# A change to a kernel

A Trainium2 kernel in raw Bass. Each change is traced through the code before it is run; then its result is given, and at the end why.

## The inputs

From the reference program:

~~~python
D_MODEL = 1024
BATCH = 1
SEQ = 256
DEPTH = 4
DEC_BATCH = 8
DEC_SEQ = 4
PAST_LEN = 1024
PAGE_SIZE = 128
N_MIXERS = 3
N_NSA = (DEPTH + 2) // 3
N_RWKV = (DEPTH + 1) // 3
N_HGRN = DEPTH // 3
D_FF = 4 * D_MODEL
D_PLE = 256
NORM_EPS = 1e-6
ROPE_THETA = 10000.0
NEG_INF = -1e30
NSA_HEADS = 16
NSA_KV_HEADS = 4
NSA_HEAD_DIM = D_MODEL // NSA_HEADS
NSA_GROUP = NSA_HEADS // NSA_KV_HEADS
NSA_KV_WIDTH = NSA_KV_HEADS * NSA_HEAD_DIM
NSA_IN_WIDTH = NSA_HEADS * NSA_HEAD_DIM + 6 * NSA_KV_WIDTH + 3 * NSA_HEADS
CMP_BLOCK = 32
CMP_HIDDEN = 4 * NSA_HEAD_DIM
SEL_BLOCK = 64
N_SELECT = 16
WINDOW = 512
NSA_Q_BLOCK = 16
FORCE_SCORE = 1e4
RWKV_HEAD_DIM = 64
RWKV_HEADS = D_MODEL // RWKV_HEAD_DIM
DECAY_LORA = 64
AAA_LORA = 64
GATE_LORA = 160
LNX_EPS = 64e-5
HGRN_EXPAND = 128
HGRN_HEADS = D_MODEL // HGRN_EXPAND
HGRN_HEAD_DIM = D_MODEL // HGRN_HEADS
HGRN_CHUNK = 32
kernel_name = 'hybrid_nsa_rwkv7_hgrn2_step'
~~~

The reference program's inputs, by name, type and shape:

~~~text
x_prompt: float32 [1, 256, 1024]
x_sample: float32 [8, 4, 1024]
cache_cmp: float32 [2, 80, 128, 2, 4, 64]
cache_slc: float32 [2, 80, 128, 2, 4, 64]
cache_win: float32 [2, 8, 512, 2, 4, 64]
state_rwkv_shift: float32 [1, 8, 1024]
state_rwkv_wkv: float32 [1, 8, 16, 64, 64]
state_hgrn: float32 [1, 8, 8, 128, 128]
page_table: int32 [8, 8]
p_prompt: float32 [4, 1, 256, 256]
p_sample: float32 [4, 8, 4, 256]
norm_mix: float32 [4, 1024]
norm_ffn: float32 [4, 1024]
w_up: float32 [4, 1024, 4096]
w_down: float32 [4, 4096, 1024]
w_ple: float32 [4, 256, 1024]
w_ple_gate: float32 [4, 1024, 1024]
nsa_w_in: float32 [2, 1024, 2608]
nsa_g_q: float32 [2, 64]
nsa_g_ks: float32 [2, 64]
nsa_g_kw: float32 [2, 64]
nsa_g_kc: float32 [2, 64]
nsa_cmp_pe: float32 [2, 2, 32, 64]
nsa_cmp_w1: float32 [2, 2, 2048, 256]
nsa_cmp_w2: float32 [2, 2, 256, 64]
nsa_w_out: float32 [2, 1024, 1024]
rwkv_mu: float32 [1, 6, 1024]
rwkv_w_r: float32 [1, 1024, 1024]
rwkv_w_k: float32 [1, 1024, 1024]
rwkv_w_v: float32 [1, 1024, 1024]
rwkv_w_o: float32 [1, 1024, 1024]
rwkv_w0: float32 [1, 1024]
rwkv_w1: float32 [1, 1024, 64]
rwkv_w2: float32 [1, 64, 1024]
rwkv_a0: float32 [1, 1024]
rwkv_a1: float32 [1, 1024, 64]
rwkv_a2: float32 [1, 64, 1024]
rwkv_g1: float32 [1, 1024, 160]
rwkv_g2: float32 [1, 160, 1024]
rwkv_k_k: float32 [1, 1024]
rwkv_k_a: float32 [1, 1024]
rwkv_r_k: float32 [1, 16, 64]
rwkv_lnx_w: float32 [1, 1024]
rwkv_lnx_b: float32 [1, 1024]
hgrn_w_in: float32 [1, 1024, 4096]
hgrn_gn: float32 [1, 128]
hgrn_w_o: float32 [1, 1024, 1024]
hgrn_lower_bounds: float32 [4, 1024]
~~~

## The kernel

This version passes the check below. Parts that the changes do not touch are left out, as marked.

~~~python
from contextlib import ExitStack, contextmanager
import numpy as np
import concourse.bass as bass
from concourse import mybir
F32 = mybir.dt.float32
F32R = mybir.dt.float32r
I32 = mybir.dt.int32
ALU = mybir.AluOpType
ACT = mybir.ActivationFunctionType
AX = mybir.AxisListType
P = 128
D = 1024
KT = D // P
SEQ = 256
DB, DT = 8, 4
NS = DB * DT
N = SEQ + NS
CH = 128
# ... lines 19 to 24 left out
HD = 64
NH = D // HD
KVH = 4
GQ = NH // KVH
PAST = 1024
PAGE = 128
NPG = PAST // PAGE
CB = 32
NCP = SEQ // CB
NCS = PAST // CB
CMPH = 256
# ... lines 36 to 43 left out
HB = 64
HLEVELS = 6
def shape_constants():
# ... lines 47 to 84 left out
    for ch in range(NCH):
# ... lines 86 to 108 left out
    slot = p // NCP
    c["slotmask"] = (slot[:, None] == np.arange(NH)[None, :]) * 1.0
    return {k: np.ascontiguousarray(v, dtype=np.float32) for k, v in c.items()}
def half_masks(c):
    return np.stack([c[n][:, :HB] + c[n][:, HB:] for n in ["ident"] + [f"lvl{lv}" for lv in range(HLEVELS)]], 1)
def columns(table):
    at, out = 0, {}
# ... lines 116 to 144 left out
class Steps:
    def __init__(self, eng, own):
        self.eng, self.own, self.n = eng, own, {}
    def __call__(self, ins, sem=None):
        sem = self.own if sem is None else sem
        self.n[id(sem)] = self.n.get(id(sem), 0) + 1
        ins.then_inc(sem, 1)
        self.eng.wait_ge(sem, self.n[id(sem)])
        return ins
NAMES = iter(range(10000))
@contextmanager
def Phase(nc, names):
    tag = next(NAMES)
    sems = {n: nc.alloc_semaphore(f"{n}_{tag}") for n in names.split()}
    with nc.Block(no_gpsimd_drain=True) as block:
        yield {"block": block, **sems}
    nc.clear_and_free_semaphores(list(sems.values()))
    nc.all_engine_barrier(sem_only=True)
def scratch(nc, name, shape, dt=F32):
    return nc.sbuf_tensor(f"{name}_{next(NAMES)}", shape, dt)
@contextmanager
def split_buffers(nc):
    with scratch(nc, "uh", [P, KT, N], F32R) as uh, scratch(nc, "ul", [P, KT, N], F32R) as ul, \
            scratch(nc, "parts", [P, NHIGH, 2, QW], F32R) as parts:
        yield uh, ul, parts
class Chip:
    def __init__(self, nc, dram, ctx):
        self.nc, self.dram = nc, dram
        sb = lambda name, shape: ctx.enter_context(nc.sbuf_tensor(name, shape, F32))
        self.h = sb("h", [P, KT, N])
        self.u = sb("u", [P, KT, N])
        self.ring = sb("ring", [P, SLOTS, QW])
        self.par = sb("par", [P, NPAR])
        self.cols, self.ncols = columns(shape_constants())
        self.const = sb("const", [P, self.ncols])
        self.bank = [ctx.enter_context(nc.psum_tensor(f"bank{b}", [P, 512], F32)) for b in range(8)]
        self.loaded = [ctx.enter_context(nc.semaphore(f"loaded{j}")) for j in range(SLOTS)]
# ... lines 182 to 187 stand in the diff
        return self.const[0:rows, at:at + w]
    def p(self, name, j=0, w=None):
        at, full = PARAMS[name]
        return self.par[:, at + j:at + j + (full if w is None else w)]
def load_quarter(ch, sp, q):
    if q < len(PLAN):
        w = PLAN[q][1]
        sp.dma_start(ch.ring[:, q % SLOTS, 0:w], ch.dram["wts"][q, :, 0:w]).then_inc(ch.loaded[q % SLOTS], 16)
# ... lines 196 to 201 left out
def ring(ch, q, w=QW):
    return ch.ring[:, q % SLOTS, 0:w]
def act_high(ch, act, first, t, hl, used, made):
# ... lines 205 to 208 left out
    act.activation(hl[:, t % depth, 0, :], ring(ch, first + t), ACT.Copy).then_inc(made, 1)
def dve_low(ch, dve, first, t, hl, made, split):
    at = t % hl.shape[1]
    dve.wait_ge(made, t + 1)
    dve.tensor_tensor(hl[:, at, 1, :], ring(ch, first + t), hl[:, at, 0, :].bitcast(F32), ALU.subtract).then_inc(split, 1)
# ... lines 214 to 218 left out
        mm = pe.matmul(out, wl, src_h(k), start=False, stop=(stop and k == 7))
    return mm
NORM = " squared summed mean rooted inverted normed cut_high cut_low"
def norm_squares(s, act, src, sq):
    for k in range(KT):
        act.activation(sq[:, k, :], src[:, k, :], ACT.Square).then_inc(s["squared"], 1)
# ... lines 225 to 227 left out
def norm_high(s, act, out, high):
    for k in range(KT):
        act.wait_ge(s["normed"], k + 1)
        act.activation(high[:, k, :], out[:, k, :], ACT.Copy).then_inc(s["cut_high"], 1)
# ... lines 232 to 234 left out
        mm = pe.matmul(ch.bank[0][:, 0:N], ch.c("ones"), sq[:, k, :], start=(k == 0), stop=(k == KT - 1))
# ... lines 236 to 239 left out
def norm_scale(ch, s, dve, src, out, r, gain):
# ... lines 241 to 243 left out
    for k in range(KT):
        if gain is None:
            ins = dve.tensor_tensor(out[:, k, :], src[:, k, :], r[:, :], ALU.mult)
        else:
            ins = dve.scalar_tensor_tensor(out[:, k, :], src[:, k, :], ch.p(gain, k, 1), r[:, :], ALU.mult, ALU.mult)
        ins.then_inc(s["normed"], 1)
# ... lines 250 to 253 left out
def first_highs(ch, s, act, first, hl, used, high_made, sq, rms, high):
    norm_squares(s, act, ch.h, sq)
    act_high(ch, act, first, 0, hl, used, high_made)
    norm_root(s, act, rms)
    norm_high(s, act, ch.u, high)
    for t in range(1, NHIGH):
        act_high(ch, act, first, t, hl, used, high_made)
# ... lines 261 to 267 left out
def norm_phase(ch, src, out, gain=None, parts=None):
# ... lines 269 to 291 left out
def tail_phase(ch, i):
# ... lines 293 to 296 left out
    with scratch(nc, "hidden_high", [P, DFF // P, N], F32R) as hh, scratch(nc, "hidden_low", [P, DFF // P, N], F32R) as hl, \
# ... lines 298 to 301 left out
        src, pw = ch.u, ch.u
# ... lines 303 to 312 left out
        with Phase(nc, "p_loaded p_high p_low src_high src_low high_made split used ple_done pw_copied evicted cut_high cut_low "
                       "squared summed_up total_done mean rooted inverted hidden hidden_low gated mixed added") as s:
            @s["block"].sync
            def _(sp):
                sp.dma_start(pT[:, :, :], ch.dram["ple"][i]).then_inc(s["p_loaded"], 16)
                refill(ch, sp, first, TAIL, s["split"])
            @s["block"].tensor
            def _(pe):
                bank = lambda e: ch.bank[e % STREAM_BANKS][:, 0:N]
                def room(e):
# ... lines 323 to 330 left out
                for n in range(OUT, PLE):
                    pe.wait_ge(s["split"], n + 1)
# ... lines 333 to 378 left out
            def _(act):
# ... lines 380 to 387 left out
                def cut(norm, t):
                    act.wait_ge(s["evicted"], (0, 40)[norm] + t + 1)
                    if norm:
                        act.activation(uh[:, t, :], ch.h[:, t, :], ACT.Copy).then_inc(s["cut_high"], 1)
                    else:
                        act.activation(uh[:, t, :], ch.h[:, t, :], ACT.Copy, scale=ch.p(gain, t, 1)).then_inc(s["cut_high"], 1)
                    if t == 0:
                        if norm:
                            act.wait_ge(s["total_done"], 1)
                        act.activation(total[:, :], ch.h[:, t, :], ACT.Square).then_inc(s["squared"], 1)
                    else:
                        if t >= 3:
                            act.wait_ge(s["summed_up"], (KT - 1) * norm + t - 2)
                        act.activation(sq[:, t % 2, :], ch.h[:, t, :], ACT.Square).then_inc(s["squared"], 1)
# ... lines 402 to 446 left out
            def _(dve):
                def low(n):
                    dve.wait_ge(s["high_made"], n + 1)
                    dve.tensor_tensor(parts[:, n % NHIGH, 1, :], ring(ch, first + n), parts[:, n % NHIGH, 0, :].bitcast(F32), ALU.subtract).then_inc(s["split"], 1)
# ... lines 451 to 453 left out
                def cut(norm, t):
                    dve.wait_ge(s["cut_high"], KT * norm + t + 1)
                    high = uh[:, t, :].bitcast(F32)
                    if norm:
                        dve.tensor_tensor(ul[:, t, :], ch.h[:, t, :], high, ALU.subtract).then_inc(s["cut_low"], 1)
                    else:
                        dve.scalar_tensor_tensor(ul[:, t, :], ch.h[:, t, :], ch.p(gain, t, 1), high, ALU.mult, ALU.subtract).then_inc(s["cut_low"], 1)
                    if t:
                        dve.wait_ge(s["squared"], KT * norm + t + 1)
                        dve.wait_ge(s["summed_up"], (KT - 1) * norm + t - 1)
                        dve.tensor_tensor(total[:, :], total[:, :], sq[:, t % 2, :], ALU.add).then_inc(s["summed_up"], 1)
# ... lines 465 to 536 left out
def hgrn_mixer(ch, i):
    nc, dram = ch.nc, ch.dram
    first = FIRST[f"h_in{i}"]
    with ExitStack() as ctx:
# ... lines 541 to 561 left out
                act.sem_inc(s["room"], 8)
# ... lines 563 to 612 left out
        with Phase(nc, "dve pool cleared logged scanned later earlier exped q_factors k_factors products picked") as s:
# ... lines 614 to 665 left out
            def _(pool):
# ... lines 667 to 671 left out
                def exponents(lv):
                    for t0, cnt, at in groups(lv):
                        half = 1 << lv
                        _, early, anchor = pairs(b, t0, cnt, half)
                        out = t2[:, :, at:at + cnt // 2].rearrange("p h (m f) -> p h m f", f=half)
                        pool.tensor_tensor(out, anchor.broadcast_to(tuple(early.shape)), early, ALU.subtract).then_inc(s["earlier"], 1)
# ... lines 678 to 731 left out
        with Phase(nc, "turned emptied") as s:
            jobs = [(src, dst, c, half) for src, dst in ((KD, ktok), (v, vtok)) for c in range(3) for half in range(2)]
            @s["block"].tensor
            def _(pe):
                for n, (src, dst, c, half) in enumerate(jobs):
                    if n >= 8:
                        pe.wait_ge(s["emptied"], n - 7)
                    rows = CH if c < 2 else NS
# ... lines 740 to 744 left out
            def _(act):
                for n, (src, dst, c, half) in enumerate(jobs):
                    rows = CH if c < 2 else NS
# ... lines 748 to 885 left out
def half_inverse(nc, ch, half, G, Lm, X, XT, T1, Lc):
# ... lines 887 to 889 left out
    rows = [slice(HB * b, HB * b + HB) for b in range(2)]
# ... lines 891 to 972 left out
def rwkv_mixer(ch, i):
    nc, dram = ch.nc, ch.dram
    first = FIRST[f"rkv{i}"]
    with ExitStack() as ctx:
# ... lines 977 to 985 left out
        with scratch(nc, "xh", [P, 2, KT, N], F32R) as xh, scratch(nc, "xl", [P, 2, KT, N], F32R) as xl, \
# ... lines 987 to 1000 left out
            def _(dve):
# ... lines 1002 to 1012 left out
                def cut(n, t):
                    dve.wait_ge(s["x_high"], 8 * n + t + 1)
                    x = (x1, x2)[n % 2][:, t, :]
                    dve.tensor_tensor(xl[:, n % 2, t, :], x, xh[:, n % 2, t, :].bitcast(F32), ALU.subtract).then_inc(s["x_low"], 1)
# ... lines 1017 to 1069 left out
            def _(act):
                act.sem_inc(s["room"], 8)
# ... lines 1072 to 1089 left out
                for n, dst in enumerate((w, a, g)):
                    for t in range(KT):
                        tt = 28 + 8 * n + t
                        act.wait_ge(s["done"], tt + 1)
                        src = ch.bank[tt % 8][:, 0:N]
# ... lines 1095 to 1169 left out
        for c in range(3):
            decode = c == 2
            T = NS if decode else CH
# ... lines 1173 to 1176 left out
            ident = ch.c("ident", T)[:, 0:T]
            head = lambda h: (h // 2, slice(HD * (h % 2), HD * (h % 2) + HD))
            if decode:
# ... lines 1180 to 1182 left out
                WY = Lm[0:2 * NS, :, :].rearrange("p a b -> p (a b)")
            with Phase(nc, "dve zeroed turned emptied paired masked loaded stored") as s:
# ... lines 1185 to 1195 left out
                def _(pe):
                    for n in range(6):
                        src, half = (a, k, v)[n // 2], n % 2
# ... lines 1199 to 1226 left out
                def _(dve):
# ... lines 1228 to 1230 left out
                    if decode:
# ... lines 1232 to 1234 left out
                        for h in range(NH):
                            m = h // 2
                            at = (m % 4) * 4 * T
                            src = ch.bank[2 * (h % 2) + m // 4][0:T, at:at + 4 * T].rearrange("p (j m t) -> p j m t", j=2, m=2)
# ... lines 1239 to 1313 left out
            par = lambda x, q: x[0:T, :].rearrange("p (m two d) -> p two m d", two=2, d=HD)[:, q, :, :]
            with Phase(nc, "dve wide_done gathered reduced scaled w_done w_copied u_done u_copied y_done y_copied s_done stored umasked added") as s:
# ... lines 1316 to 1367 left out
                def _(act):
                    if not decode:
                        act.wait_ge(s["w_done"], 1)
                        for q in range(2):
                            act.activation(par(W, q), ch.bank[q][0:T, :].rearrange("p (m d) -> p m d", d=HD), ACT.Copy).then_inc(s["w_copied"], 1)
                    act.wait_ge(s["u_done"], 1)
                    for q in range(2):
                        act.activation(U[0:T, 512 * q:512 * (q + 1)], ch.bank[2 + q][0:T, :], ACT.Copy).then_inc(s["u_copied"], 1)
                    act.wait_ge(s["y_done"], 1)
                    for q in range(2):
                        for f in range(2):
                            pp = slice(HD * q, HD * (q + 1))
                            act.activation(yT[pp, 4 * f:4 * f + 4, tok], ch.bank[4 + 2 * q + f][pp, 0:4 * T].rearrange("p (m t) -> p m t", m=4),
                                           ACT.Copy).then_inc(s["y_copied"], 1)
                    act.wait_ge(s["y_copied"], 4)
                @s["block"].vector
                def _(dve):
                    step = Steps(dve, s["dve"])
                    if decode:
                        for h in range(NH):
# ... lines 1388 to 1390 left out
                            dve.tensor_reduce(WY[:, hc(h)].unsqueeze(2), wide[h % 2].rearrange("p (b i) -> p i b", b=DB), AX.X, ALU.add).then_inc(s["reduced"], 1)
                        dve.wait_ge(s["w_done"], 1)
                        dve.wait_ge(s["reduced"], NH)
                        for q in range(2):
                            own = WY[NS:2 * NS, :].rearrange("p (m two d) -> p two m d", two=2, d=HD)[:, q, :, :]
                            step(dve.tensor_tensor(par(W, q), ch.bank[q][0:T, :].rearrange("p (m d) -> p m d", d=HD), own, ALU.add), s["w_copied"])
                        dve.wait_ge(s["u_copied"], 2)
                        for h in range(NH):
# ... lines 1399 to 1404 left out
                            for m in ([h // 2 - 1] if h % 2 and h > 1 else []) + ([h // 2] if h == NH - 1 else []):
# ... lines 1406 to 1409 left out
                                step(dve.tensor_tensor(S0[:, m, :, :], S0[:, m, :, :], ec[:, m, NCH:].unsqueeze(2).broadcast_to((P, DB, HD)), ALU.mult), s["added"])
# ... lines 1411 to 1420 left out
                def _(sp):
                    if decode:
                        for m in range(1, KT, 2):
                            sp.wait_ge(s["added"], m + 1)
                            sp.dma_start(dram["wkv_s"][:, m - 1:m + 1], S0[:, m - 1:m + 1]).then_inc(s["stored"], 16)
                        sp.wait_ge(s["stored"], 16 * KT // 2)
        halves = [slice(0, KT // 2), slice(KT // 2, KT)]
        with Phase(nc, "dve summed centred squared sum2 meaned logged rooted prod summed3") as s:
# ... lines 1429 to 1469 left out
                    dve.wait_ge(s["rooted"], f + 1)
                    step(dve.tensor_tensor(yT[:, half, :], yT[:, half, :], x2[:, half, :], ALU.mult))
                    step(dve.tensor_tensor(u[:, half, :], yT[:, half, :], v[:, half, :], ALU.add))
SCALE = HD ** -0.5
NBLK = DB * NCS + NCP
NORMED = 12
PAIRS = CB // 2
NCB = PAGE // CB
# ... lines 1478 to 1484 stand in the diff
OWN = KVH * NCP + 1
TINY = 1.1754944e-38
def cut(region, at, *shape):
    ap = region[:, at:at + int(np.prod(shape))]
    if len(shape) == 1:
        return ap
    names = "abcd"[:len(shape)]
    return ap.rearrange(f"p ({' '.join(names)}) -> p {' '.join(names)}", **dict(zip(names, shape)))
def load_pair(ch, sp, n_, dst, pt, bp):
    for b2 in range(2):
        b = 2 * bp + b2
        for j in range(NPG):
            page = sp.value_load(pt[0:1, b * NPG + j:b * NPG + j + 1], min_val=0, max_val=79)
            sp.dma_start(dst[:, b2, j, :].unsqueeze(1), ch.dram[f"slc{n_}"][bass.ds(page, 1), :, :].rearrange("a p c -> p a c")).then_inc(ch.pair_loaded[bp % 2], 16)
        sp.dma_start(dst[:, b2, NPG:, :], ch.dram[f"winT{n_}"][b]).then_inc(ch.pair_loaded[bp % 2], 16)
def load_cmp(ch, sp, n_, xp, pt, c, first=0, last=CPG):
    with sp.Fori(first // 4, last // 4) as g:
        for m in range(4):
            page = sp.value_load(pt[0:1, bass.ds(g * 4 + (c * CPG + m), 1)], min_val=0, max_val=79)
            src = ch.dram[f"cmp{n_}"][bass.ds(page, 1), :, :].rearrange("a p c -> p a c")
            sp.dma_start(xp[:, c % 2, bass.ds(g * 4 + m, 1), :], src).then_inc(ch.cmp_loaded[c % 2], 16)
def nsa_mixer(ch, i):
    nc, dram = ch.nc, ch.dram
    n_ = i // 3
    first = FIRST[f"nsa_in{i}"]
    nsa_before = ch.nsa_done
    with ExitStack() as ctx:
        sb = lambda name, shape, dt=F32: ctx.enter_context(scratch(nc, name, shape, dt))
        shared = sb("shared", [P, 2 * NT * 4 * P])
        q, qr = cut(shared, 0, KT, N), cut(shared, KT * N, KT, N)
        kv = cut(shared, 2 * KT * N, 12, N)
        spare = (2 * KT + 12) * N
        gl = sb("gl", [48, N])
        cmpT = sb("cmpT", [P, 4, NBLK])
# ... lines 1519 to 1531 stand in the diff
                sp.wait_ge(s["pt_loaded"], 16)
                for t in range(20):
                    sp.wait_ge(s["split"], t + 1)
# ... lines 1535 to 1540 stand in the diff
            @s["block"].tensor
            def _(pe):
                norm_sum(ch, s, pe, sq)
                pe.wait_ge(s["cut_low"], KT)
                for n in range(20):
                    pe.wait_ge(s["split"], n + 1)
                    pe.wait_ge(s["room"], n + 1)
                    pe_quarter(pe, n, parts, ch.bank[n % 8][:, 0:N], lambda k: uh[:, k, :], lambda k: ul[:, k, :]).then_inc(s["done"], 1)
                pe.wait_ge(s["gates_split"], 1)
                pe.wait_ge(s["room"], 21)
# ... lines 1551 to 1554 left out
                mm.then_inc(s["gates_done"], 1)
            @s["block"].scalar
            def _(act):
                act.sem_inc(s["room"], 8)
                first_highs(ch, s, act, first, parts, s["done"], s["high_made"], sq, rms, uh)
                for n in range(NHIGH, 20 + LAG):
                    if n < 20:
                        act_high(ch, act, first, n, parts, s["done"], s["high_made"])
                    elif n == 20:
                        wait_loaded(ch, act, first + 20)
                        act.wait_ge(s["done"], 17)
                        act.activation(parts[:, 20 % NHIGH, 0, 0:KT * 48], ring(ch, first + 20, KT * 48), ACT.Copy).then_inc(s["gates_high"], 1)
                    if n >= LAG:
                        t = n - LAG
                        act.wait_ge(s["done"], t + 1)
                        act.activation(q[:, t, :] if t < KT else kv[:, t - KT, :], ch.bank[t % 8][:, 0:N], ACT.Copy).then_inc(s["room"], 1)
                act.wait_ge(s["gates_done"], 1)
                act.activation(gl[:, :], ch.bank[4][0:48, 0:N], ACT.Sigmoid).then_inc(s["room"], 1)
                act.wait_ge(s["room"], 8 + 21)
            @s["block"].vector
            def _(dve):
# ... lines 1576 to 1605 stand in the diff
                    load_cmp(ch, sp, n_, xp, pt, c)
                sp.wait_ge(s["rotated"], NORMED)
                sp.dma_start(dram[f"rows{n_}"], kv[:, :, :]).then_inc(s["rows_out"], 16)
# ... lines 1609 to 1628 stand in the diff
                        if z == 0:
                            pe.wait_ge(ch.cmp_loaded[c % 2], 16 * CPG * (2 * nsa_before + c // 2 + 1))
                            if y >= 2:
                                pe.wait_ge(s["hid_made"], y - 1)
                        for m in range(4 * z, 4 * z + 4):
                            mh, j = m // 16, m % 16
                            mm = pe.matmul(ch.bank[y % 2][:, mh * CPG * PGC:(mh + 1) * CPG * PGC], wt(e, j, mh),
# ... lines 1636 to 1646 stand in the diff
                        pe.wait_ge(s["hid_made"], y + 1)
                        if y >= 2:
                            pe.wait_ge(s["copied"], y - 1)
                        for mh in range(2):
                            mm = pe.matmul(ch.bank[2 + y % 2][0:HD, 0:CPG * PGC], w2[:, y % 2, mh, :], hid[:, y % 2, mh, :], start=(mh == 0), stop=(mh == 1))
                        mm.then_inc(s["stored"], 1)
                    for t in range(NORMED):
                        if x == sum_slot(t):
# ... lines 1655 to 1662 left out
                            pe.matmul(ch.bank[7][:, 0:N], ch.c("rot"), qtile(t), start=True, stop=True).then_inc(s["turned"], 1)
            @s["block"].scalar
            def _(act):
                def square(t):
                    if t >= NSQ:
                        act.wait_ge(s["rotated"], t - NSQ + 1)
                    act.activation(sq[t % NSQ], qtile(t), ACT.Square).then_inc(s["squared"], 1)
                for t in range(NSQ):
# ... lines 1671 to 1681 stand in the diff
                        if y >= 2:
                            act.wait_ge(s["stored"], y - 1)
                        for mh in range(2):
                            ins = act.activation(hid[:, y % 2, mh, :], ch.bank[y % 2][:, mh * CPG * PGC:(mh + 1) * CPG * PGC],
                                                 ACT.Gelu_apprx_tanh, bias=bias[:, y % 2, mh:mh + 1])
                        ins.then_inc(s["hid_made"], 1)
                    for t in range(NORMED):
                        if x == sum_slot(t) + 1:
                            act.wait_ge(s["meaned"], t + 1)
                            act.activation(sq[t % NSQ], sq[t % NSQ], ACT.Sqrt).then_inc(s["rooted"], 1)
                        if t >= NSQ and x == sum_slot(t) - 4:
                            square(t)
# ... lines 1694 to 1708 stand in the diff
                        if x == sum_slot(t):
                            dve.wait_ge(s["summed"], t + 1)
                            dve.tensor_scalar(sq[j], ch.bank[6][:, 0:N], 1.0 / HD, EPS, ALU.mult, ALU.add).then_inc(s["meaned"], 1)
                        if x == sum_slot(t) + 2:
                            dve.wait_ge(s["rooted"], t + 1)
                            step(dve.reciprocal(sq[j], sq[j]), s["inverted"])
                            gain = f"{'gq' if t < KT else 'gks' if t < 10 else 'gkw'}{n_}"
                            dve.scalar_tensor_tensor(qtile(t), qtile(t), ch.p(gain), sq[j], ALU.mult, ALU.mult).then_inc(s["normed"], 1)
                        if x == turn_slot(t):
                            dve.wait_ge(s["turned"], t + 1)
                            dve.wait_ge(s["normed"], t + 1)
# ... lines 1720 to 1735 stand in the diff
                        dve.wait_ge(s["stored"], y + 1)
                        for g in range(KVH):
                            dst = cmpT[64 * (g % 2):64 * (g % 2) + 64, 2 * e + g // 2, c * CPG * NCB:(c + 1) * CPG * NCB]
                            src = ch.bank[2 + y % 2][0:HD, 0:CPG * PGC].rearrange("p (a g b) -> p a g b", g=KVH, b=NCB)[:, :, g, :]
                            ins = dve.tensor_copy(dst.rearrange("p (a b) -> p a b", b=NCB), src)
                        ins.then_inc(s["copied"], 1)
                dve.wait_ge(s["copied"], UNITS)
                dve.wait_ge(s["rotated"], NORMED)
        ch.nsa_done += 1
        early.close()
        kcn = sb("kcn", [P, 2, NBLK])
        vcs = sb("vcs", [NCS, DB, 2 * P])
        vbd = cut(shared, spare, KT, P)
# ... lines 1749 to 1753 left out
        raw = [sb("raw", [P, 2, NT, 4 * P]), cut(shared, 0, 2, NT, 4 * P)]
        grow = sb("grow", [P, DB // 2, 3])
        with ExitStack() as inner:
            isb = lambda name, shape: inner.enter_context(scratch(nc, name, shape))
            ksq, vcp, vrep, g48 = isb("ksq", [P, 2, NBLK]), isb("vcp", [NCP, 2 * P]), isb("vrep", [P, 2 * P]), isb("g48", [P, 4, 48])
            B = NBLK
            with Phase(nc, "dve built squared summed meaned rooted gates_t gates_c turned copied vcp_done vcp_c rep_done rows_done") as s:
                @s["block"].tensor
                def _(pe):
                    for c in range(3):
                        T = CH if c < 2 else NS
                        mm = pe.transpose(ch.bank[0][0:T, c * 48:(c + 1) * 48], gl[:, c * CH:c * CH + T], ch.c("ident", 48)[:, 0:48])
                    mm.then_inc(s["gates_t"], 1)
                    pe.wait_ge(s["squared"], 2)
                    for hp in range(2):
                        mm = pe.matmul(ch.bank[1 + hp][:, 0:B], ch.c("headsum"), ksq[:, hp, :], start=True, stop=True)
                    mm.then_inc(s["summed"], 1)
                    for hp in range(2):
                        mm = pe.transpose(ch.bank[3][0:NCP, hp * P:(hp + 1) * P], cmpT[:, 2 + hp, DB * NCS:B], ch.c("ident"))
# ... lines 1773 to 1779 left out
                    pe.matmul(ch.bank[5][:, 0:2 * P], ch.c("rep8", NCP), vcp[:, :], start=True, stop=True).then_inc(s["rep_done"], 1)
                    for n in range(4):
                        if n >= 2:
                            pe.wait_ge(s["copied"], n - 1)
                        for j in range(4):
                            b, hp = 2 * n + j // 2, j % 2
                            mm = pe.transpose(ch.bank[6 + n % 2][0:NCS, j * P:(j + 1) * P], cmpT[:, 2 + hp, b * NCS:(b + 1) * NCS], ch.c("ident"))
                        mm.then_inc(s["turned"], 1)
                    for n in range(4):
                        pe.wait_ge(s["copied"], 3 + n)
                        T = CH if n < 2 else NS
                        for j, t in enumerate((6, 7, 10, 11) if n < 3 else (8, 9)):
                            c = min(n, 2)
                            mm = pe.transpose(ch.bank[6 + n % 2][0:T, j * P:(j + 1) * P], kv[:, t, c * CH:c * CH + T], ch.c("ident"))
                        mm.then_inc(s["turned"], 1)
                @s["block"].scalar
                def _(act):
                    for hp in range(2):
                        act.activation(ksq[:, hp, :], cmpT[:, hp, :], ACT.Square).then_inc(s["squared"], 1)
                    for n in range(8):
                        act.wait_ge(s["turned"], n + 1)
                        bank = ch.bank[6 + n % 2]
                        if n < 4:
                            act.activation(vcs[:, 2 * n:2 * n + 2, :].rearrange("p b c -> p (b c)"), bank[0:NCS, :], ACT.Copy).then_inc(s["copied"], 1)
                        elif n < 7:
                            T = CH if n < 6 else NS
                            act.activation(vtok[0:T, n - 4, :, :].rearrange("p b c -> p (b c)"), bank[0:T, :], ACT.Copy).then_inc(s["copied"], 1)
                        else:
                            act.activation(wnew[:, :], bank[0:NS, 0:2 * P], ACT.Copy).then_inc(s["copied"], 1)
                    act.wait_ge(s["meaned"], 2)
                    for hp in range(2):
                        act.activation(ksq[:, hp, :], ksq[:, hp, :], ACT.Sqrt).then_inc(s["rooted"], 1)
                    act.wait_ge(s["copied"], 8)
# ... lines 1813 to 1848 left out
        with ExitStack() as inner:
# ... lines 1850 to 1857 left out
            with Phase(nc, "dve moved cs_done cshift cexp cp_done cpt_done cpt_copied s_done shifted exp_done scaled turned copied pv_done o_copied stored") as s:
                @s["block"].sync
                def _(sp):
                    load_pair(ch, sp, n_, raw[0], pt, 0)
                    for b in range(DB):
                        sp.dma_start(dram[f"win_out{n_}"][b, 0:WIN - DT, :], dram[f"win{n_}"][b, DT:WIN, :]).then_inc(s["stored"], 16)
                        sp.dma_start(dram[f"win_out{n_}"][b, WIN - DT:WIN, 0:256], wnew[DT * b:DT * (b + 1), :]).then_inc(s["stored"], 16)
                        sp.dma_start(dram[f"win_out{n_}"][b, WIN - DT:WIN, 256:512],
                                     vtok[DT * b:DT * (b + 1), 2, 2:4, :].rearrange("p a c -> p (a c)")).then_inc(s["stored"], 16)
                    sp.wait_ge(s["stored"], 48 * DB)
# ... lines 1868 to 1918 left out
                def _(act):
# ... lines 1920 to 1932 left out
                    for n, (c, t) in enumerate(jobs):
# ... lines 1934 to 1942 left out
                        for m in range(4):
                            act.activation(pr[:, n % 2, m, 0:K], pr[:, n % 2, m, 0:K], ACT.Exp, scale=SCALE,
                                           bias=hst[:, n % 2, 1, m:m + 1], accum_out=hst[:, n % 2, 2, m:m + 1]).then_inc(s["exp_done"], 1)
# ... lines 1946 to 1995 left out
        with ExitStack() as inner:
# ... lines 1997 to 2005 left out
            with Phase(nc, "dve cs_done win_done s_done s_free shifted exp_done pcs_done imp_done pt_done pt_copied pv_done combined o_turned o_copied") as s:
# ... lines 2007 to 2013 left out
                def _(pe):
# ... lines 2015 to 2021 left out
                    for bp in range(DB // 2):
# ... lines 2023 to 2045 left out
                        for j in range(4):
# ... lines 2047 to 2049 left out
                            for m in range(4 if j < 3 else 3):
                                src = (pw[:, m * P:(m + 1) * P] if j == 0 else ps[:, (4 * j - 4 + m) * P:(4 * j - 3 + m) * P] if j < 3
# ... lines 2052 to 2073 left out
                def _(act):
                    def out(bp):
                        act.wait_ge(s["o_turned"], bp + 1)
                        for hp in range(2):
                            for hh in range(2):
                                pp = slice(64 * hh, 64 * hh + 64)
                                src = ch.bank[6][pp, 256 + hp * P:256 + (hp + 1) * P].rearrange("p (b a s g t) -> p a s b g t", b=2, a=2, s=2, g=GQ)[:, hp, hh, :, :, :]
# ... lines 2081 to 2106 left out
                def _(dve):
                    step = Steps(dve, s["dve"])
                    bias = lambda j: step(dve.tensor_scalar(hs[:, 3 + j:4 + j], hs[:, j:j + 1], -SCALE, None, ALU.mult), s["shifted"])
# ... lines 2110 to 2154 left out
        ch = Chip(nc, dram, ctx)
# ... lines 2156 to 2178 left out
def slabs(w, tiles, width=P):
# ... lines 2180 to 2194 left out
def pack(i):
# ... lines 2196 to 2226 left out
    par = {}
# ... lines 2228 to 2230 left out
    for n in range(2):
        for a in ("gq", "gks", "gkw", "gkc"):
            par[f"{a}{n}"] = np.tile(i["nsa_g_" + a[1:]][n], 2)[:, None]
    par["mu"] = feat(i["rwkv_mu"][0])
    for a, b in (("w0", "w0"), ("a0", "a0"), ("kk", "k_k"), ("ka", "k_a"), ("lnw", "lnx_w"), ("lnb", "lnx_b")):
        par[a] = feat(i["rwkv_" + b][0])
# ... lines 2237 to 2268 left out
def split(y):
    y = y.transpose(2, 1, 0).reshape(N, -1)
    return y[:SEQ][None], y[SEQ:].reshape(DB, DT, -1)
def unpack(r):
    hp, hs = split(r["y"])
# ... lines 2274 to 2283 left out
def kernel(**inputs):
# ... lines 2285 to 2288 left out
    dram = {k: nc.dram_tensor("in_" + k, v.shape, mybir.dt.from_np(v.dtype), kind="ExternalInput").ap() for k, v in arrays.items()}
    for k, shape in OUTS.items():
        dram[k] = nc.dram_tensor("out_" + k, shape, F32, kind="ExternalOutput").ap()
# ... lines 2292 to 2294 left out
~~~

## The check

Each version is built for the chip and then run in the instruction-level simulator with its race detector on. The run must end, and the outputs must be finite and agree with the reference within bounds. A version can fail by a data race, a semaphore race, a deadlock, NaN or inf, wrong values, a read of memory that it has not written, or a refusal by the build. The simulator fills memory that was never written with NaN and refuses most reads of bytes that still belong to an earlier tile.

## Change 1, to the kernel above

~~~diff
--- before.py
+++ after.py
@@ -182,6 +182,7 @@
         self.cmp_loaded = [ctx.enter_context(nc.semaphore(f"cmp_loaded{j}")) for j in range(2)]
         self.pair_loaded = [ctx.enter_context(nc.semaphore(f"pair_loaded{j}")) for j in range(2)]
         self.w1_loaded = ctx.enter_context(nc.semaphore("w1_loaded"))
+        self.w1_rest_loaded = ctx.enter_context(nc.semaphore("w1_rest_loaded"))
         self.nsa_done = 0
     def c(self, name, rows=P):
         at, w = self.cols[name]
@@ -1478,7 +1479,7 @@
 PGC = KVH * NCB
 DPG = DB * NPG
 CPG = 16
-OWN_SLOTS = 16
+OWN_SLOTS = 8
 NSQ = 5
 NT = NPG + WIN // P
 W1_HERE = PAIRS - KT * N // CMPH
@@ -1519,13 +1520,17 @@
         pt = sb("pt", [1, DB * NPG], I32)
         qtile = lambda t: q[:, t, :] if t < KT else kv[:, t - 4 if t < 10 else t - 2, :]
         rtile = lambda t: qr[:, t, :] if t < KT else qtile(t)
+        own = cut(shared, spare, 2, PAIRS, OWN)
+        at = spare + 2 * PAIRS * OWN
+        w2, pe_rows = cut(shared, at, 2, 2, HD), cut(shared, at + 4 * HD, 2, PAIRS)
+        at += 4 * HD + 2 * PAIRS
         early = ExitStack()
         w1 = early.enter_context(scratch(nc, "w1", [P, (PAIRS + W1_HERE) * CMPH]))
         w1_rest = ch.u[:, :, :].rearrange("p k n -> p (k n)")
         front = ExitStack()
         uh, ul, parts = front.enter_context(split_buffers(nc))
         sq, rms = front.enter_context(scratch(nc, "squares", [P, KT, N])), front.enter_context(scratch(nc, "rms", [P, N]))
-        with Phase(nc, "done room pt_loaded high_made split gates_high gates_split gates_done" + NORM) as s:
+        with Phase(nc, "done room pt_loaded w2_loaded filled high_made split gates_high gates_split gates_done" + NORM) as s:
             @s["block"].sync
             def _(sp):
                 sp.dma_start(pt[:, :], dram["pages"]).then_inc(s["pt_loaded"], 16)
@@ -1535,6 +1540,8 @@
                     load_quarter(ch, sp, first + t + SLOTS)
                     if t == 8:
                         sp.dma_start(w1[:, 0:PAIRS * CMPH], dram["w1"][2 * n_]).then_inc(ch.w1_loaded, 16)
+                        sp.dma_start(pe_rows, dram["pe"][n_]).then_inc(s["w2_loaded"], 16)
+                        sp.dma_start(w2, dram["w2"][n_]).then_inc(s["w2_loaded"], 16)
                 sp.dma_start(w1[:, PAIRS * CMPH:], dram["w1"][2 * n_ + 1, :, 0:W1_HERE * CMPH]).then_inc(ch.w1_loaded, 16)
                 sp.wait_ge(s["gates_split"], 1)
                 load_quarter(ch, sp, first + 20 + SLOTS)
@@ -1576,30 +1583,38 @@
                 first_lows(ch, s, dve, first, parts, s["high_made"], s["split"], rms, f"nmix{i}", uh, ul)
                 for t in range(NHIGH, 20):
                     dve_low(ch, dve, first, t, parts, s["high_made"], s["split"])
+                    if t >= 16:
+                        e, hp = divmod(t - 16, 2)
+                        dve.wait_ge(s["room"], 8 + KT + 2 * e + hp + 1)
+                        for hh in range(2):
+                            g = 2 * hp + hh
+                            for par in range(2):
+                                src = kv[64 * hh:64 * hh + 64, 2 * e + hp, 0:SEQ].rearrange("p (b j f) -> p f j b", j=PAIRS, f=2)[:, par, :, :]
+                                dve.tensor_copy(own[64 * par:64 * par + 64, e, :, g * NCP:(g + 1) * NCP], src)
+                dve.wait_ge(s["w2_loaded"], 32)
+                dve.tensor_copy(own[:, :, :, OWN - 1:OWN], pe_rows.unsqueeze(3)).then_inc(s["filled"], 1)
                 dve.wait_ge(s["gates_high"], 1)
                 wt = ring(ch, first + 20, KT * 48)
                 dve.tensor_tensor(parts[:, 20 % NHIGH, 1, 0:KT * 48], wt, parts[:, 20 % NHIGH, 0, 0:KT * 48].bitcast(F32), ALU.subtract).then_inc(s["gates_split"], 1)
+                dve.wait_ge(s["filled"], 1)
         front.close()
         xp = early.enter_context(scratch(nc, "xp", [P, 2, CPG, 2 * PAIRS * PGC]))
-        own = cut(shared, spare, 2, PAIRS, OWN)
-        at = spare + 2 * PAIRS * OWN
         hid, hid_own = cut(shared, at, 2, 2, CPG * PGC), cut(shared, at + 4 * CPG * PGC, 2, 2, OWN - 1)
         at += 4 * CPG * PGC + 4 * (OWN - 1)
-        w2, pe_rows, bias = cut(shared, at, 2, 2, HD), cut(shared, at + 4 * HD, 2, PAIRS), cut(shared, at + 4 * HD + 2 * PAIRS, 2, 2)
-        at += 4 * HD + 2 * PAIRS + 4
+        bias = cut(shared, at, 2, 2)
+        at += 4
+        own_rows = early.enter_context(scratch(nc, "own_rows", [64 + OWN, CMPH]))
         sq = [cut(shared, at + j * N, N) for j in range(NSQ)]
         assert at + NSQ * N <= 2 * NT * 4 * P
         UNITS = 2 * (DPG // CPG)
         unit_start = lambda x: OWN_SLOTS + 8 * x
         sum_slot, turn_slot = (lambda t: 4 * t + 2), (lambda t: 4 * t + 12)
-        with Phase(nc, "dve w2_loaded rows_out filled own_made biased hid_own own_stored made hid_made stored copied "
+        with Phase(nc, "dve rows_out own_made own_moved own_turned biased hid_own own_stored made hid_made stored copied "
                    "squared summed meaned rooted inverted normed turned rotated sq_free") as s:
             @s["block"].sync
             def _(sp):
-                sp.dma_start(pe_rows, dram["pe"][n_]).then_inc(s["w2_loaded"], 16)
-                sp.dma_start(w2, dram["w2"][n_]).then_inc(s["w2_loaded"], 16)
+                sp.dma_start(w1_rest, dram["w1"][2 * n_ + 1, :, W1_HERE * CMPH:]).then_inc(ch.w1_rest_loaded, 16)
                 load_cmp(ch, sp, n_, xp, pt, 0, 0, CPG // 2)
-                sp.dma_start(w1_rest, dram["w1"][2 * n_ + 1, :, W1_HERE * CMPH:]).then_inc(ch.w1_loaded, 16)
                 load_cmp(ch, sp, n_, xp, pt, 1)
                 for c in range(2, DPG // CPG):
                     sp.wait_ge(s["made"], 2 * (c - 1))
@@ -1609,20 +1624,22 @@
                 sp.wait_ge(s["rows_out"], 16)
             @s["block"].tensor
             def _(pe):
-                def wt(e, j, mh):
+                def pair(e, j):
                     j += e * PAIRS
                     buf, j = (w1, j) if j < PAIRS + W1_HERE else (w1_rest, j - PAIRS - W1_HERE)
-                    return buf[:, (2 * j + mh) * P:(2 * j + mh + 1) * P]
-                pe.wait_ge(s["filled"], 1)
+                    return buf[:, j * CMPH:(j + 1) * CMPH]
+                wt = lambda e, j, mh: pair(e, j)[:, mh * P:(mh + 1) * P]
+                rows = [slice(64 * e, 64 * e + OWN) for e in range(2)]
+                pe.wait_ge(ch.w1_loaded, 32 * (nsa_before + 1))
                 for x in range(unit_start(UNITS) + 4):
                     if x < OWN_SLOTS:
                         for m in range(4 * x, 4 * x + 4):
-                            e, mh, j = m // 32, m // 16 % 2, m % 16
-                            if m % 32 == 0:
-                                pe.wait_ge(ch.w1_loaded, 16 * (3 * nsa_before + 2 * e + 1))
-                            mm = pe.matmul(ch.bank[4 + e][:, 64 * mh:64 * mh + OWN], wt(e, j, mh), own[:, e, j, :], start=(j == 0), stop=(j == 15))
-                            if m % 32 == 31:
-                                mm.then_inc(s["own_made"], 1)
+                            j, e = divmod(m, 2)
+                            if e and j == W1_HERE:
+                                pe.wait_ge(ch.w1_rest_loaded, 16 * (nsa_before + 1))
+                            mm = pe.matmul(ch.bank[4][rows[e], 0:CMPH], own[:, e, j, :], pair(e, j), start=(j == 0), stop=(j == 15))
+                        if x == OWN_SLOTS - 1:
+                            mm.then_inc(s["own_made"], 1)
                     elif x < unit_start(UNITS):
                         y, z = (x - OWN_SLOTS) // 8, (x - OWN_SLOTS) % 8
                         c, e = y // 2, y % 2
@@ -1636,11 +1653,18 @@
                                            xp[:, c % 2, :, (e * PAIRS + j) * PGC:(e * PAIRS + j + 1) * PGC], start=(j == 0), stop=(j == 15))
                         if z == 7:
                             mm.then_inc(s["made"], 1)
-                    if x == OWN_SLOTS + 5:
+                    if x == OWN_SLOTS + 2:
+                        pe.wait_ge(s["own_moved"], 2)
+                        for mh in range(2):
+                            for e in range(2):
+                                mm = pe.transpose(ch.bank[5][:, 64 * (2 * e + mh):64 * (2 * e + mh) + OWN], own_rows[rows[e], mh * P:(mh + 1) * P],
+                                                  ch.c("ident")[rows[e], rows[e]])
+                        mm.then_inc(s["own_turned"], 1)
+                    if x == OWN_SLOTS + 7:
                         pe.wait_ge(s["hid_own"], 2)
                         for e in range(2):
                             for mh in range(2):
-                                mm = pe.matmul(ch.bank[4 + e][0:HD, 128:128 + OWN - 1], w2[:, e, mh, :], hid_own[:, e, mh, :], start=(mh == 0), stop=(mh == 1))
+                                mm = pe.matmul(ch.bank[4][0:HD, 256 + 32 * e:256 + 32 * e + OWN - 1], w2[:, e, mh, :], hid_own[:, e, mh, :], start=(mh == 0), stop=(mh == 1))
                         mm.then_inc(s["own_stored"], 1)
                     if x > unit_start(1) and (x - OWN_SLOTS) % 8 == 3:
                         y = (x - OWN_SLOTS) // 8 - 1
@@ -1671,11 +1695,18 @@
                     square(t)
                 load_cmp(ch, act, n_, xp, pt, 0, CPG // 2, CPG)
                 for x in range(unit_start(UNITS) + 4):
-                    for e in range(2):
-                        if x == 8 * e + 9:
-                            act.wait_ge(s["biased"], e + 1)
-                            act.activation(hid_own[:, e, 0, :], ch.bank[4 + e][:, 0:OWN - 1], ACT.Gelu_apprx_tanh, bias=bias[:, e, 0:1])
-                            act.activation(hid_own[:, e, 1, :], ch.bank[4 + e][:, 64:64 + OWN - 1], ACT.Gelu_apprx_tanh, bias=bias[:, e, 1:2]).then_inc(s["hid_own"], 1)
+                    if x == OWN_SLOTS:
+                        act.wait_ge(s["own_made"], 1)
+                        for e in range(2):
+                            rows = slice(64 * e, 64 * e + OWN)
+                            act.activation(own_rows[rows, :], ch.bank[4][rows, 0:CMPH], ACT.Copy).then_inc(s["own_moved"], 1)
+                    if x == OWN_SLOTS + 4:
+                        act.wait_ge(s["biased"], 1)
+                        for e in range(2):
+                            for mh in range(2):
+                                ins = act.activation(hid_own[:, e, mh, :], ch.bank[5][:, 64 * (2 * e + mh):64 * (2 * e + mh) + OWN - 1],
+                                                     ACT.Gelu_apprx_tanh, bias=bias[:, e, mh:mh + 1])
+                            ins.then_inc(s["hid_own"], 1)
                     if x > unit_start(1) and (x - OWN_SLOTS) % 8 == 1:
                         y = (x - OWN_SLOTS) // 8 - 1
                         act.wait_ge(s["made"], y + 1)
@@ -1694,15 +1725,6 @@
             @s["block"].vector
             def _(dve):
                 step = Steps(dve, s["dve"])
-                for e in range(2):
-                    for hp in range(2):
-                        for hh in range(2):
-                            g = 2 * hp + hh
-                            for par in range(2):
-                                src = kv[64 * hh:64 * hh + 64, 2 * e + hp, 0:SEQ].rearrange("p (b j f) -> p f j b", j=PAIRS, f=2)[:, par, :, :]
-                                dve.tensor_copy(own[64 * par:64 * par + 64, e, :, g * NCP:(g + 1) * NCP], src)
-                dve.wait_ge(s["w2_loaded"], 32)
-                dve.tensor_copy(own[:, :, :, OWN - 1:OWN], pe_rows.unsqueeze(3)).then_inc(s["filled"], 1)
                 for x in range(unit_start(UNITS) + 5):
                     for t in range(NORMED):
                         j = t % NSQ
@@ -1720,16 +1742,14 @@
                             step(dve.tensor_tensor(sq[j], ch.bank[7][:, 0:N], ch.c("sin"), ALU.mult), s["sq_free"])
                             step(dve.tensor_tensor(rtile(t), qtile(t), ch.c("cos"), ALU.mult))
                             dve.tensor_tensor(rtile(t), rtile(t), sq[j], ALU.add).then_inc(s["rotated"], 1)
-                    for e in range(2):
-                        if x == 8 * e + 8:
-                            dve.wait_ge(s["own_made"], e + 1)
-                            dve.tensor_copy(bias[:, e, 0:1], ch.bank[4 + e][:, OWN - 1:OWN])
-                            dve.tensor_copy(bias[:, e, 1:2], ch.bank[4 + e][:, 64 + OWN - 1:64 + OWN]).then_inc(s["biased"], 1)
-                    if x == OWN_SLOTS + 6:
+                    if x == OWN_SLOTS + 3:
+                        dve.wait_ge(s["own_turned"], 1)
+                        dve.tensor_copy(bias, ch.bank[5][:, 0:4 * 64].rearrange("p (e m c) -> p e m c", e=2, m=2)[:, :, :, OWN - 1]).then_inc(s["biased"], 1)
+                    if x == OWN_SLOTS + 8:
                         dve.wait_ge(s["own_stored"], 1)
                         for e in range(2):
                             for g in range(KVH):
-                                dve.tensor_copy(cmpT[64 * (g % 2):64 * (g % 2) + 64, 2 * e + g // 2, DB * NCS:], ch.bank[4 + e][0:HD, 128 + g * NCP:128 + (g + 1) * NCP])
+                                dve.tensor_copy(cmpT[64 * (g % 2):64 * (g % 2) + 64, 2 * e + g // 2, DB * NCS:], ch.bank[4][0:HD, 256 + 32 * e + g * NCP:256 + 32 * e + (g + 1) * NCP])
                     if x > unit_start(1) and (x - OWN_SLOTS) % 8 == 4:
                         y = (x - OWN_SLOTS) // 8 - 1
                         c, e = y // 2, y % 2
~~~

### Trace

1. Hunks in order.
- Chip: new semaphore `w1_rest_loaded`.
- Constants: `OWN_SLOTS` 16 → 8.
- Allocation: `own`, `w2`, `pe_rows` are cut from `shared` before phase 1. Phase 1 gains `w2_loaded`, `filled`.
- Phase 1 sync: the `pe_rows` and `w2` DMAs move to t == 8.
- Phase 1 vector: the `own` fill moves into t = 16..19.
- Phase 2 set-up: `hid`, `hid_own` offsets change; `own_rows` [97, 256] is new; semaphores `own_moved`, `own_turned` are new.
- Phase 2 sync: the `w1_rest` DMA comes first, on its own semaphore.
- Phase 2 tensor: `own` becomes stationary, output in bank 4; transposes into bank 5 at x = 10; the w2 product goes to bank 4 at x = 15.
- Phase 2 scalar: copies at x = 8, Gelu at x = 12.
- Phase 2 vector: fill removed, bias at x = 11, `cmpT` copies at x = 16.

2. Offsets. N = 288, KT = 8, `PAIRS` = 16, `OWN` = 33, `shared` = 2·12·512 = 12288 floats. `spare` = 28·288 = 8064. `own` takes 1056 → 9120, `w2` 256 → 9376, `pe_rows` 32 → 9408. `hid` takes 1024 and `hid_own` 128 → 10560, bias → 10564, `sq` 5·288 → 12004. The assert holds and nothing overlaps `q`, `qr`, `kv`. `own_rows` adds 1024 bytes per partition beside `xp`, after `front.close()`. Ring, `par` and `const` sizes are left out, so no total can be formed.

3. Fill in phase 1. Does the vector engine read `kv` before it is written? Scalar does `act.sem_inc(s["room"], 8)`, then one increment per evicted t. Tile idx of `kv` is t = 8 + idx, so its eviction brings room to 8 + 8 + idx + 1. The wait is `8 + KT + 2 * e + hp + 1`: 17 at t = 16, 18 at t = 17, 20 at t = 19. These match, and tiles 0..3 are the ones read. Both sides of each copy are [64, 16, 8]. Over par, g and e every column 0..31 of `own` is filled; column 32 comes from `pe_rows`. The chain closes.

4. Can those waits deadlock phase 1? `dve_low` for t precedes the wait. Eviction 8 happens in scalar iteration 8 + `LAG`. The printed `act.wait_ge(s["done"], 17)` before slot `20 % NHIGH` fits `NHIGH` = 4, so `act_high(n)` needs done n − 3. With 8 banks and `room`, a lag up to 8 is workable: at n = 16 it needs done 13, while 17 splits exist. At t = 19 eviction 11 is at n ≤ 19, needing done 16, with 20 splits issued. The gate split comes after the fill and needs only `gates_high`, which needs done 17. `LAG` itself is left out; nothing printed gives a cycle.

5. `w2_loaded`: two DMAs of 16, waited at 32, so both have landed. `filled` sits on the last copy and vector waits for it before the block ends; the phase barrier orders phase 2's PE reads of `own` and `w2`. The phase 2 waits on `w2_loaded` and `filled` go together with the names in every printed line.

6. Weight semaphores. `w1_loaded` now gets two DMAs per NSA layer: 32, and PE waits `32 * (nsa_before + 1)`: 32, then 64. `W1_HERE` = 16 − 2304/256 = 7. For e = 1, j + 16 < 23 means j < 7 is in `w1`; j = 7 is the first in `w1_rest`. The loop `divmod(m, 2)` meets e = 1, j = 7 at m = 15, x = 3, and waits `w1_rest_loaded` there. Later unit reads come after it in PE order. The DMA slice is 9·256 = 2304 columns, equal to `ch.u` flattened.

7. Own product. Stationary [128, 33], moving [128, 256], output 33 partitions at 0 or 64, 1 KiB of bank 4. Two groups are open in one bank at once: does one `start` clear the other's bits? The Trainium skill's PSUM page gives the zero region as the bank times ⌈M/32⌉ quadrants from the first partition: 0..63 for e = 0, 64..127 for e = 1. They are disjoint, so the sums survive. Both have full-row operands and differ only in column tile, which may share a bank. `own_made` is on m = 31, the last; PE completes in order.

8. Transposes. Scalar copies rows 0..32 and 64..96 into `own_rows` and increments `own_moved` to 2; PE waits for 2 at x = 10. Each input is [33, 128] and the identity is `[rows[e], rows[e]]`, the diagonal block on the same partitions. Outputs are [128, 33] at bank 5 columns 0, 128, 64, 192. Rows 33..63 of `own_rows` are never read. Operand shapes and start partitions 0 and 64 are legal.

9. A suspicion on bank 5: with `for e` innermost, consecutive transposes contract at partitions 0 and at 64, so they are different row tiles writing one bank and the same quadrants. The skill's PSUM page says different row tiles cannot access one bank at the same time and that software must order them. No wait stands between these four. On silicon this is a real hazard. Whether the simulator overlaps two matmuls of one in-order queue is not shown by any printed line. This stays open as the one risk.

10. Bias and Gelu. The bank 5 view `(e m c)`, c = 64, index 32 gives [128, 2, 2], matching `bias` and written columns only. Row 32 of the product is the `pe_rows` column, so the value is right. Scalar waits `biased` 1, after vector has read bank 5, so two engines do not share it at once. `hid_own` reaches 2; PE waits for 2 at x = 15.

11. Bank 4 reuse. At x = 15 PE writes columns 256..319 of partitions 0..63. Scalar's reads of bank 4 ended before `own_moved` 2, which PE waited for at x = 10. The groups e = 0 and e = 1 run one after the other. Vector reads after `own_stored` with matching columns `256 + 32 * e + g * NCP`.

12. Slot order. Chain: PE x = 7 → scalar 8 → PE 10 → vector 11 → scalar 12 → PE 15 → vector 16. Vector at x = 10 needs `summed` 3 from PE x = 10, behind the transposes; those need scalar x = 8, which before it needs only `meaned` 2 from vector x = 6. No cycle. Last trips: `unit_start(8)` = 72; scalar x = 73, PE x = 75 < 76, vector x = 76 < 77. The last turn slot is 56, so all 12 rotations fit. Bias is ready before the first unit Gelu at x = 17.

13. Weighing. Counts, layouts, bank contents and slot order all close. The riskiest new access is the alternating row-tile writes to bank 5 in step 9; only PE's in-order completion and the wait on `own_moved` stand behind it, and a strict tiling check could call it a bank conflict. A smaller risk is the extra 1 KiB of SBUF. The forecast is a pass, with a bank conflict as the leading alternative.

Verdict before the run: it passes the check (chance of passing: 66 in 100).

### Result

The version failed with a data race.

~~~text
PsumBankConflict: PSUM bank conflict (core 0): PE WRITE(bank5) and the earlier PE WRITE(bank5) both use PSUM bank 5, partitions 0-31, and nothing orders them: the earlier instruction is PE instruction #559 and engine PE is only synchronized with PE instructions through #546. PSUM collision: two Tensor Engine matmuls from different row tiles (stationary operands at SBUF partitions 0 and 64, tiling mode 64x128) write the same PSUM bank quadrant (partitions 0-127 and 0-127) without ordering. The PE array runs different row tiles of one tiling mode concurrently; on trn2 this is NRT error 1004 (PSUM_COLLISION) at 4 or more fp32 columns per matmul and silently wrong sums at 1-2 columns.
Prior Instruction I-1512 :  PE Matmult wait:S[own_moved_14]>=2 out=[dt.float32@bank5_set:[[512, 128], [1, 33]]] in=[dt.float32@const_set:[[3898, 33], [1, 33]], dt.float32@own_rows_13_set:[[256, 33], [1, 128]]] start_tensor_calc=True stop_tensor_calc=True is_transpose=True tile_size=(64, 128) tile_position=(0, 0) 
Current Instruction I-1513 :  PE Matmult out=[dt.float32@bank5_set+128:[[512, 128], [1, 33]]] in=[dt.float32@const_set+249536:[[3898, 33], [1, 33]], dt.float32@own_rows_13_set+16384:[[256, 33], [1, 128]]] start_tensor_calc=True stop_tensor_calc=True is_transpose=True tile_size=(64, 128) tile_position=(64, 0) 
~~~

## Trying a fix

Step 9 found it: I-1512 and I-1513 are the transposes for e = 0 and e = 1 of `mh` = 0, from partitions 0 and 64 into bank 5. Only #546 is synchronized; the earlier write is #559. Grouping by e leaves one crossing, which needs a completion wait.

~~~diff
--- before.py
+++ after.py
@@ -1656,9 +1656,10 @@
                     if x == OWN_SLOTS + 2:
                         pe.wait_ge(s["own_moved"], 2)
-                        for mh in range(2):
-                            for e in range(2):
+                        for e in range(2):
+                            for mh in range(2):
                                 mm = pe.transpose(ch.bank[5][:, 64 * (2 * e + mh):64 * (2 * e + mh) + OWN], own_rows[rows[e], mh * P:(mh + 1) * P],
                                                   ch.c("ident")[rows[e], rows[e]])
-                        mm.then_inc(s["own_turned"], 1)
+                            mm.then_inc(s["own_turned"], 1)
+                            pe.wait_ge(s["own_turned"], e + 1)
                     if x == OWN_SLOTS + 7:
                         pe.wait_ge(s["hid_own"], 2)
@@ -1744,5 +1745,5 @@
                             dve.tensor_tensor(rtile(t), rtile(t), sq[j], ALU.add).then_inc(s["rotated"], 1)
                     if x == OWN_SLOTS + 3:
-                        dve.wait_ge(s["own_turned"], 1)
+                        dve.wait_ge(s["own_turned"], 2)
                         dve.tensor_copy(bias, ch.bank[5][:, 0:4 * 64].rearrange("p (e m c) -> p e m c", e=2, m=2)[:, :, :, OWN - 1]).then_inc(s["biased"], 1)
                     if x == OWN_SLOTS + 8:
~~~

Both e = 0 transposes finish before `own_turned` reaches 1 and PE starts e = 1, so no two row tiles write bank 5 unordered. Vector now waits for 2, after all four outputs. PE waits only on its own earlier instructions, so no cycle arises, and no space is added. What remains is a later fault that the stop hid, in the Gelu, bank 4 or `cmpT` steps, whose counts close. A pass is likely. Chance of passing: 88 in 100.

The patched version passed the check.

The run confirms that the pair no longer conflicts and that the stop hid no second fault that the check reports; the patched version was not run on a chip. The patch cures the fault, giving up the overlap of the two row tiles. The wait at `e + 1` = 2 orders nothing needed as far as the printed lines show: none of them has PE write bank 5 later in this phase, though a few of PE's lines are left out. No run tested it alone. "Only #546 is synchronized" is false: the message says "through #546".

## Why change 1 failed

The rule is on the PSUM page of the Trainium skill: different row tiles may not write one bank at the same time, and software must order them. Before the change the own products were not transposed; they contracted over all 128 partitions, and each e had its own bank in `ch.bank[4 + e]`.

A chip would be expected to meet the same fault (not run): the page reports error 1004 from four fp32 columns per matmul, and each transpose here writes 33.

The trace in hindsight. Step 9 found the exact place: "they are different row tiles writing one bank and the same quadrants", with no wait between the four. It went wrong in leaving this open over whether the simulator overlaps two matmuls of one queue. Step 13 then set "PE's in-order completion" behind it and forecast a pass. In-order completion does not keep two row tiles from running together. The printed facts were enough: start partitions 0 and 64, one bank, 33 columns, no wait.

Step 8 ended with "Operand shapes and start partitions 0 and 64 are legal". That is true of each instruction alone and says nothing of the pair.

Step 7 rightly separated column tiles with full-row operands from row tiles, and those products stand in the patched version. The smaller risk in step 13, 1 KiB more SBUF, is in the patched version too and did no harm there.

To carry over. When a change adds transposes or matmuls with short contractions starting at different partitions, such as 0 and 64, in one tiling mode, check that each row tile writes its own PSUM bank or its own quadrants of the bank, or that a wait or an explicit drain orders them. Queue order and disjoint columns are not enough.
